# A change to a kernel

A Trainium2 kernel in raw Bass. Each change is traced through the code before it is run; then its result is given, and at the end why.

## The inputs

From the reference program:

~~~python
D_MODEL = 1024
BATCH = 1
SEQ = 1024
DEPTH = 1
DEC_BATCH = 1
DEC_SEQ = 64
PAST_LEN = 512
CHUNK = 64
QBLOCK = 128
EPS = 1e-6
MLA_HEADS = 8
Q_LORA = 256
KV_LORA = 128
NOPE_DIM = 64
ROPE_DIM = 32
V_DIM = 64
QK_DIM = NOPE_DIM + ROPE_DIM
ATT_WIDTH = MLA_HEADS * V_DIM
ROPE_BASE = 10000.0
GM_HEADS = 8
GM_HEAD_DIM = 64
GM_WIDTH = GM_HEADS * GM_HEAD_DIM
GM_CHUNK = 128
MIX_WIDTH = ATT_WIDTH + GM_WIDTH
IN_COLS = Q_LORA + KV_LORA + ROPE_DIM + 2 * GM_WIDTH
N_GROUPS = 4
EXPERTS_PER_GROUP = 8
N_EXPERTS = N_GROUPS * EXPERTS_PER_GROUP
TOP_K = 2
D_EXPERT = 256
MOE_BLOCK = 128
kernel_name = "hymba_mla_gmlp_hmoe_stream_step"
_drawn_inputs = setup_inputs
def setup_inputs(seed: int = 0) -> dict:
    key = jax.random.key(seed)
    ks = iter(jax.random.split(key, 40))
    def nrm(shape, scale):
        return jax.random.normal(next(ks), shape, jnp.float32) * scale
    def gain(shape):
        return 1.0 + nrm(shape, 0.02)
    L, D = DEPTH, D_MODEL
    return {
        "x_prompt": nrm((BATCH, SEQ, D), 1.0),
        "x_sample": nrm((DEC_BATCH, DEC_SEQ, D), 1.0),
        "cache_ckv": nrm((L, DEC_BATCH, PAST_LEN, KV_LORA), 1.0),
        "cache_krope": nrm((L, DEC_BATCH, PAST_LEN, ROPE_DIM), 1.0),
        "c_prompt": nrm((BATCH, D), 1.0),
        "c_sample": nrm((DEC_BATCH, D), 1.0),
        "w_ada": nrm((L, D, 6 * D), 0.3 * D ** -0.5),
        "b_ada": nrm((L, 6 * D), 0.01),
        "g_norm_mix": gain((L, D)),
        "w_in": nrm((L, D, IN_COLS), D ** -0.5),
        "g_q_lat": gain((L, Q_LORA)),
        "w_uq": nrm((L, Q_LORA, MLA_HEADS * QK_DIM), Q_LORA ** -0.5),
        "g_kv_lat": gain((L, KV_LORA)),
        "w_ukv": nrm((L, KV_LORA, MLA_HEADS * (NOPE_DIM + V_DIM)), KV_LORA ** -0.5),
        "g_qnorm": gain((L, QK_DIM)),
        "g_knorm": gain((L, QK_DIM)),
        "g_ln_v": gain((L, GM_WIDTH)),
        "b_ln_v": nrm((L, GM_WIDTH), 0.02),
        "w_spatial": nrm((L, GM_HEADS, GM_CHUNK, GM_CHUNK), GM_CHUNK ** -0.5),
        "b_spatial": gain((L, GM_HEADS, GM_CHUNK)),
        "g_out_attn": gain((L, ATT_WIDTH)),
        "g_out_gmlp": gain((L, GM_WIDTH)),
        "w_out": nrm((L, MIX_WIDTH, D), MIX_WIDTH ** -0.5),
        "g_norm_ffn": gain((L, D)),
        "w_router_group": nrm((L, D, N_GROUPS), D ** -0.5),
        "b_router_group": nrm((L, N_GROUPS), 0.01),
        "w_router_expert": nrm((L, D, N_EXPERTS), D ** -0.5),
        "b_router_expert": nrm((L, N_EXPERTS), 0.01),
        "w_gate_e": nrm((L, N_EXPERTS, D, D_EXPERT), D ** -0.5),
        "w_up_e": nrm((L, N_EXPERTS, D, D_EXPERT), D ** -0.5),
        "w_down_e": nrm((L, N_EXPERTS, D_EXPERT, D), D_EXPERT ** -0.5),
    }
def setup_inputs(seed=0):
    import zlib
    import numpy as np
    out = dict(_drawn_inputs(seed))
    spreads = {}
    factors = {'b_ada': 3.529,
     'g_q_lat': 8.0,
     'g_kv_lat': 7.297,
     'g_qnorm': 8.0,
     'g_knorm': 8.0,
     'g_ln_v': 2.8,
     'b_ln_v': 2.97,
     'b_spatial': 8.0,
     'g_out_attn': 8.0,
     'g_out_gmlp': 8.0,
     'g_norm_ffn': 8.0,
     'b_router_group': 8.0,
     'b_router_expert': 8.0}
    for name, (base, spread) in spreads.items():
        noise = np.random.default_rng([zlib.crc32(name.encode()), seed]).standard_normal(out[name].shape)
        drawn = base * np.exp(spread * noise) if base else spread * noise
        out[name] = __import__('jax').numpy.asarray(drawn.astype(out[name].dtype))
    for name, factor in factors.items():
        out[name] = (out[name] * factor).astype(out[name].dtype)
    return out
~~~

## The kernel

This version passes the check below. Parts that the changes do not touch are left out, as marked.

~~~python
from contextlib import ExitStack
import numpy as np
import concourse.bass as bass
from concourse import mybir
F32 = mybir.dt.float32
BF16 = mybir.dt.bfloat16
I32 = mybir.dt.int32
U32 = mybir.dt.uint32
ALU = mybir.AluOpType
ACT = mybir.ActivationFunctionType
AXX = mybir.AxisListType.X
P = 128
D = 1024
KD = D // P
NT = 8
SEQ = NT * P
DEC = 64
# ... lines 18 to 82 left out
        b, _, before = self.at[tag]
# ... lines 84 to 114 left out
def build_in(nc, a, o, ctx):
# ... lines 116 to 206 left out
    x_att = sb("x_att", [P, 2, D])
    late_base = cursor[0]
    tmp2 = sb("tmp2", [P, D])
    bc_next = sb("bc_next", [P, 3, D])
# ... lines 211 to 213 left out
    h2 = sb("h2", [P, D])
# ... lines 215 to 228 left out
    st2 = sb("st2", [P, 80])
# ... lines 230 to 388 left out
    s_rs = sem("reciprocal_roots_ready")
    act_step, dve_step, pool_step = (Signal(sem(f"{n}_step")) for n in ("act", "dve", "pool"))
# ... lines 391 to 394 left out
    LAST = len(seq) - 1
# ... lines 396 to 436 left out
    s_x2 = sem("residual_ready")
    s_x2sq = sem("residual_square_sum_ready")
    s_yfree = sem("out_projection_read")
    s_h2 = sem("ffn_input_ready")
# ... lines 441 to 445 left out
    s_st2 = {k: sem(f"stored_{k}") for k in ("x2_0", "x2_1", "h2")}
# ... lines 447 to 577 left out
    def store_residual(eng, s):
        t = seq[s]
        R = ROWS[t]
        eng.wait_ge(s_x2, s + 1 + (s == LAST))
        eng.dma_start(z_d[P * t:P * t + R], x_att[:R, s % 2]).then_inc(s_st2[f"x2_{s % 2}"], 16)
    def store_ffn_input(eng, s):
        t = seq[s]
        R = ROWS[t]
        eng.wait_ge(s_h2, s + 1)
        eng.dma_start(h2_d[P * t:P * t + R], h2[:R]).then_inc(s_st2["h2"], 16)
# ... lines 588 to 605 left out
    def _(sp):
# ... lines 607 to 700 left out
        for s, t in enumerate(seq):
# ... lines 702 to 707 left out
            if s >= 2:
                store_tail(sp, s - 2)
                sp.wait_ge(s_st2[f"x2_{s % 2}"], 16 * (s // 2))
            sp.dma_start(x_att[:R, s % 2], x_rows[t]).then_inc(s_ld2["x"][s % 2], 16)
# ... lines 712 to 755 left out
    def _(g):
        do = Serial(g, pool_step)
        do(g.memset(vecs[:], 0.0))
        g.sem_inc(s_const, 1)
        do(g.memset(ident[:], 0.0))
        do(g.affine_select(out=ident[:], in_=ident[:], compare_op=ALU.not_equal, fill=1.0, base=0, pattern=[[-1, P]], channel_multiplier=1))
        g.sem_inc(s_const, 1)
# ... lines 763 to 767 left out
        do(g.affine_select(out=tri[:], in_=tri[:], compare_op=ALU.is_gt, fill=0.0, base=0, pattern=[[1, P]], channel_multiplier=-1))
# ... lines 769 to 774 left out
                do(g.memset(start_of[:, group, r:r + 1], float(start)))
                do(g.memset(limit_of[:, group, r:r + 1], float(start + CAPS[r])))
        g.sem_inc(s_const, 1)
        n_roots = 0
        def rstd(dst, src):
            nonlocal n_roots
            n_roots += 1
            g.wait_ge(s_ms, n_roots)
            do(g.tensor_scalar(dst, src, EPS, None, ALU.add))
            g.tensor_tensor(dst, dst, mhalf[:dst.shape[0], 0:dst.shape[1]], ALU.pow).then_inc(s_rs, 1)
        rstd(st[:, 16:20], st[:, 8:12])
        rstd(st[:DEC, 2:3], st[:DEC, 0:1])
        for _ in early_keys:
            rstd(st[:P, 32:40], st[:P, 32:40])
        def tile_rows(kt):
            return DEC if kt == SAMPLE else P
        for i, t in enumerate(seq):
            R = ROWS[t]
            rstd(st[:R, 14:16], st[:R, 12:14])
            if i < LAST:
                r = ROWS[seq[i + 1]]
                n = (i + 1) % 2
                rstd(st[:r, 2 + n:3 + n], st[:r, n:n + 1])
            for kt in kvs(i):
                rstd(st[:tile_rows(kt), 32:40], st[:tile_rows(kt), 32:40])
            if i:
                rstd(st[:ROWS[seq[i - 1]], 41:42], st[:ROWS[seq[i - 1]], 41:42])
            if i == LAST:
                rstd(st[:P, 32:40], st[:P, 32:40])
            rstd(st[:R, 50:51], st[:R, 49:50])
            rstd(st[:R, 52:60], st[:R, 52:60])
        filled(g, ("q1", END))
        g.wait_ge(s_rs, n_roots)
        do(g.memset(first_rows[QK:KM, :], 0.0))
        do(g.memset(first_rows[QK:KM, 0:DEC], 1.0))
        def query_mask(s):
            t = seq[s]
            if s >= 2:
                g.wait_ge(s_heads, s - 1)
            g.wait_ge(s_rs, n_roots)
            g.tensor_scalar(qT[QK:KM, s % 2], bcast(first_rows[QK:KM].unsqueeze(1), [NT, H, P]),
                            ident[QK:KM, QK + t:QK + t + 1], None, ALU.mult).then_inc(s_qmask, 1)
        GT = g.tensor_tensor
        def total(out, a, b, c):
            tree = folded[:].rearrange("p (x y n) -> p x y n", x=a, y=b)
            half = c // 2
            do(GT(tree, out[1][:, :, :, 0:half], out[1][:, :, :, half:c], ALU.add))
            while half > 2:
                half //= 2
                do(GT(tree[:, :, :, 0:half], tree[:, :, :, 0:half], tree[:, :, :, half:2 * half], ALU.add))
            do(GT(out[0].unsqueeze(3), tree[:, :, :, 0:1], tree[:, :, :, 1:2], ALU.add))
        def expert_order():
            g.wait_ge(s_ranks, 1)
            do(GT(looked[:], ranked[:], bcast(by_place(expert_id[:]).unsqueeze(3), all4), ALU.mult))
            total((order_f[:].rearrange("p (g r) -> p g r", r=EG), looked[:].rearrange("p e g r -> p g r e")), NG, EG, EG)
            do(g.tensor_copy(order_i[:], order_f[:]))
            g.sem_inc(s_fold, 1)
        def early_bases():
            for table, out in ((start_of, base[:, 0, :]), (limit_of, limit[:])):
                do(GT(looked[:], ranked[:], bcast(table[:].unsqueeze(1), all4), ALU.mult))
                total((by_place(out), looked[:]), EG, NG, EG)
            for i in range(EARLY):
                do(GT(base[:, i + 1, :], base[:, i, :], early[:, 1, i, :], ALU.add))
            do(GT(rankb[:], base[:, 0:EARLY], early[:, 0], ALU.add))
            g.sem_inc(s_fold, 1)
        query_mask(1)
        do(g.memset(kT[QK:KM, 0, :], NEG))
        do(g.affine_select(out=kT[QK:KM, 0, :], in_=kT[QK:KM, 0, :], compare_op=ALU.is_ge, fill=0.0, base=-DEC, pattern=[[1, SEQ]], channel_multiplier=-P))
        do(g.affine_select(out=kT[QK:KM, 0, :], in_=kT[QK:KM, 0, :], compare_op=ALU.is_ge, fill=0.0, base=P - 1, pattern=[[-1, SEQ]], channel_multiplier=P))
        g.sem_inc(s_kmask, 1)
        rstd(st[:P, 41:42], st[:P, 41:42])
        for s, t in enumerate(seq):
            if s:
                r = ROWS[seq[s - 1]]
                rstd(st2[:r, 42:43], st2[:r, 42:43])
            if s >= 2:
                r = ROWS[seq[s - 2]]
                rstd(st2[:r, 41:42], st2[:r, 40:41])
            if 1 <= s < LAST:
                query_mask(s + 1)
# ... lines 855 to 861 stand in the diff
        g.wait_ge(s_st2["h2"], 16 * (LAST + 1))
        g.wait_ge(s_tab, 1)
        U = lambda idx: bass.IndirectOffsetOnAxis(idx.bitcast(U32), 0)
        def tokens(par, idx):
            g.indirect_dma_start(xg[:, par], None, h2_d, U(idx), bounds_check=TOK - 1, oob_is_err=False).then_inc(s_xg[par], 16)
        def rows_in(k, idx):
            g.indirect_dma_start(acc[:, (k + 2) % NG], None, z_d, U(idx), bounds_check=TOK - 1, oob_is_err=False).then_inc(s_acc[k], 16)
        def first_rows_out(k, idx):
            g.indirect_dma_start(z_d, U(idx), acc[:, (k + 2) % NG], None, bounds_check=TOK - 1, oob_is_err=False).then_inc(s_zsc[k], 16)
        def last_rows_out(k, prompt_idx, sample_idx):
            g.indirect_dma_start(y_p[0], U(prompt_idx), acc[:, (k + 2) % NG], None, bounds_check=SEQ - 1, oob_is_err=False).then_inc(s_ysc[k], 16)
            g.indirect_dma_start(y_s[0], U(sample_idx), acc[:, (k + 2) % NG], None, bounds_check=DEC - 1, oob_is_err=False).then_inc(s_ysc[k], 16)
        at = lambda kind, b: ids[:, kind, b:b + 1]
        def scattered(b):
            g.wait_ge(s_zsc[b % NG], 16 * (b // NG + 1))
        def residual_rows(m):
            if m >= NG:
                scattered(m - NG)
                g.wait_ge(s_ysc[m % NG], 32 * (m // NG))
            if m == 2:
                g.wait_ge(s_sums, 2)
            for b in range(max(0, m - NG + 1), m):
                if clashing(b, m):
                    scattered(b)
            rows_in(m % NG, at(TOKEN, m))
        def gathered_before(m):
            return max([m - 2] + [b + 1 for b in range(max(0, m - NG + 1), m) if clashing(b, m)])
        tokens(0, at(TOKEN, 0))
        tokens(1, at(TOKEN, 1))
        for i in range(2):
            g.wait_ge(s_st2[f"x2_{i}"], 16 * len(range(i, len(seq), 2)))
        for m in (0, 1):
            residual_rows(m)
        for b in (2, 3):
            g.wait_ge(s_xTp, b - 1)
            tokens(b % 2, at(TOKEN, b))
        g.wait_ge(s_tab, 2)
        for b in range(NU):
            if b + 4 < NU:
                g.wait_ge(s_xTp, b + 3)
                tokens(b % 2, at(TOKEN, b + 4))
            for m in range(2, NU):
                if gathered_before(m) == b:
                    residual_rows(m)
            g.wait_ge(s_sum, b + 1)
            first_rows_out(b % NG, at(FIRST, b))
            last_rows_out(b % NG, at(PROMPT_ROW, b), at(SAMPLE_ROW, b))
        g.wait_ge(s_tab, 3)
        n_ov = g.value_load(ovf_i[0:1, MAXOV:MAXOV + 1], min_val=0, max_val=MAXOV)
        for b in range(NU - NG, NU):
            scattered(b)
            g.wait_ge(s_ysc[b % NG], 32 * (b // NG + 1))
        n0 = pool_step.n
        uses0 = len(range(0, NU, NG))
        def overflow(j):
            g.wait_ge(s_xTp, j + NU)
            g.tensor_copy(gi[:].unsqueeze(2), ids[:, :, bass.ds(j + NU, 1)]).then_inc(pool_step.sem, 1)
            g.wait_ge(pool_step.sem, j + (n0 + 1))
            g.sem_inc(s_over, 1)
            tokens(0, gi[:, TOKEN:TOKEN + 1])
            rows_in(0, gi[:, TOKEN:TOKEN + 1])
            g.wait_ge(s_sum, j + (NU + 1))
            g.sem_inc(s_over, 1)
            first_rows_out(0, gi[:, FIRST:FIRST + 1])
            last_rows_out(0, gi[:, PROMPT_ROW:PROMPT_ROW + 1], gi[:, SAMPLE_ROW:SAMPLE_ROW + 1])
            g.wait_ge(s_zsc[0], j * 16 + 16 * (uses0 + 1))
            g.sem_inc(s_over, 1)
            g.wait_ge(s_ysc[0], j * 32 + 32 * (uses0 + 1))
            g.sem_inc(s_over, 1)
        def tables():
            g.wait_ge(s_tab, 5)
        overflow_blocks(g, n_ov, tables, overflow)
    @block.tensor
    def _(pe):
        mm = nc.tensor.matmul
        tr = lambda out, in_, r: nc.tensor.transpose(out, in_, ident[:r, :r])
        def ada(j):
            g, k = divmod(j, KD)
            pe.wait_ge(s_ada[j % 3], 16 * (j // 3 + 1))
            if j == 0:
# ... lines 942 to 1140 left out
        def h2T_(s):
            t = seq[s]
            R = ROWS[t]
            pe.wait_ge(s_h2, s + 1)
            for half in range(2):
                ps = b2.claim(pe, (f"h2T{half}", t))
                for j in range(4):
                    ins = tr(ps[:, j * P:j * P + R], h2[:R, (4 * half + j) * P:(4 * half + j + 1) * P], R)
# ... lines 1149 to 1159 left out
        def x2T_(s, half):
            pe.wait_ge(s_x2, s + 1 + (half if s == LAST else 0))
            ps = b2.claim(pe, (f"x2T{half}", seq[s]))
            for j in range(4):
                ins = tr(ps[:, j * P:(j + 1) * P], x_att[:, s % 2, (4 * half + j) * P:(4 * half + j + 1) * P], P)
# ... lines 1165 to 1376 left out
    def x2_squares(act, s, do, sig):
        R = ROWS[seq[s]]
        act.wait_ge(s_x2, s + 1)
        do(nc.scalar.activation(junk2[:R], x_att[:R, s % 2], ACT.Square, scale=D ** -0.5, accum_out=st2[:R, 40:41]), sig[id(s_x2sq)])
        act.sem_inc(s_ms, 1)
    @block.scalar
    def _(act):
        do = Serial(act, act_step)
        A = nc.scalar.activation
        sig = {id(x): Signal(x) for x in (s_ss, s_hTa, s_lat, s_sqk, s_u, s_gv, s_sqq, s_prob, s_x2sq)}
        rows = [(R_BADA, w["b_ada"][0].rearrange("(r n) -> r n", n=P), 48), (R_G1, w["g_norm_mix"][0].rearrange("(r n) -> r n", n=P), 8),
# ... lines 1388 to 1391 left out
        for r, src, k in rows:
# ... lines 1393 to 1403 left out
        def kv(kt):
# ... lines 1405 to 1417 left out
            act.sem_inc(s_sqk, 1)
# ... lines 1419 to 1422 left out
        def hT_half(i):
# ... lines 1424 to 1437 left out
            act.sem_inc(s_hTa, 1)
# ... lines 1439 to 1447 left out
        act.sem_inc(s_css, 1)
# ... lines 1449 to 1459 left out
        for i, t in enumerate(seq):
# ... lines 1461 to 1466 left out
            for rows, c in pieces:
                done(A(lat[:R, i % 2, c], rows, ACT.Copy), b1.free(("lat", t)))
            act.wait_ge(b1.free(("lat", t)), b1.at[("lat", t)][2] + len(pieces))
            act.sem_inc(s_lat, 1)
# ... lines 1471 to 1474 left out
            act.sem_inc(s_lss, 1)
# ... lines 1476 to 1485 left out
            for rows, c in pieces:
                done(A(u_sb[:R, i % 2, c], rows, ACT.Gelu_apprx_tanh), b1.free(("u", t)))
            act.wait_ge(b1.free(("u", t)), b1.at[("u", t)][2] + len(pieces))
            act.sem_inc(s_u, 1)
# ... lines 1490 to 1497 left out
            for rows, c in pieces:
                done(A(gv[:R, c], rows, ACT.Gelu_apprx_tanh), b1.free(("gv", t)))
            act.wait_ge(b1.free(("gv", t)), b1.at[("gv", t)][2] + len(pieces))
            act.sem_inc(s_gv, 1)
# ... lines 1502 to 1508 left out
            act.sem_inc(s_sqq, 1)
# ... lines 1510 to 1520 left out
        def prep(s):
            t = seq[s]
            for kt in key_tiles[t]:
# ... lines 1524 to 1526 left out
                act.sem_inc(s_keys, 1)
# ... lines 1528 to 1531 left out
            act.sem_inc(s_qkT, 1)
        def exps(s, h):
# ... lines 1534 to 1539 left out
            if n > 512:
                do(A(prob[:R, u % 2, 0:512], psum[bank][:R, :], ACT.Exp, bias=st2[:R, h:h + 1], accum_out=st2[:R, c:c + 1]))
                do(A(prob[:R, u % 2, 512:n], psum[bank + 1][:R, 0:n - 512], ACT.Exp, bias=st2[:R, h:h + 1], accum_out=st2[:R, c + 8:c + 9]), sig[id(s_prob)])
            else:
                do(A(prob[:R, u % 2, 0:n], psum[bank][:R, 0:n], ACT.Exp, bias=st2[:R, h:h + 1], accum_out=st2[:R, c:c + 1]), sig[id(s_prob)])
# ... lines 1545 to 1558 left out
        def router_exponentials(n, a, b):
# ... lines 1560 to 1562 left out
            act.sem_inc(s_ry, 1)
        def last_squares(half):
            c = slice(half * 512, (half + 1) * 512)
            act.wait_ge(s_x2, LAST + 1 + half)
            do(A(junk2[:, c], x_att[:, LAST % 2, c], ACT.Square, scale=D ** -0.5, accum_out=st2[:, 44 + half:45 + half]), sig[id(s_x2sq)])
        def turned(name, s):
# ... lines 1569 to 1574 left out
            act.sem_inc(s_turned, 1)
# ... lines 1576 to 1586 left out
        for v in range(2):
            act.wait_ge(s_gmp, v + 1)
            act.wait_ge(s_h2, LAST + 1)
            for half in range(2):
                do(A(gate_m[:, v, half * 512:(half + 1) * 512], psum[3 + 2 * v + half][:], ACT.Copy))
            act.sem_inc(s_gmr, 1)
# ... lines 1593 to 1631 left out
    def _(dve):
        do = Serial(dve, dve_step)
        V = nc.vector
        def signal(s):
            dve.sem_inc(s, 1)
        def rstd(n=[0], signalled=False):
            n[0] += 1
            if not signalled:
                dve.sem_inc(s_ms, 1)
            dve.wait_ge(s_rs, n[0])
# ... lines 1642 to 1669 left out
        def x_norm(i):
            R = ROWS[seq[i]]
            dve.wait_ge(s_ss, i + 1)
            rstd()
# ... lines 1674 to 1695 left out
        def kv(kt):
# ... lines 1697 to 1710 left out
            rstd()
# ... lines 1712 to 1721 left out
        rstd()
# ... lines 1723 to 1761 left out
        def mix(i):
# ... lines 1763 to 1773 left out
            else:
                rstd()
# ... lines 1776 to 1779 left out
        def mix_end():
            rstd(signalled=True)
            mix_scale(P)
        for i, t in enumerate(seq):
            R = ROWS[t]
            dve.wait_ge(s_lss, i + 1)
            rstd()
# ... lines 1787 to 1809 left out
            rstd()
# ... lines 1811 to 1821 left out
            rstd()
# ... lines 1823 to 1836 left out
        rows_a = [(gate_a, A2, B2), [bc_next[:, j] for j in range(3)]]
        rows_of = lambda s: rows_a[0 if seq[s] == SAMPLE else 1]
        def residual(s, half):
            R = ROWS[seq[s]]
            dve.wait_ge(s_y, 2 * s + half + 1)
            for rows, c in strips(psum[6], seq[s], 512):
                c = slice(half * 512 + c.start, half * 512 + c.stop)
                do(V.tensor_tensor(tmp2[:R, c], rows, rows_of(s)[0][:R, c], ALU.mult))
            signal(s_yfree)
            if half:
                dve.wait_ge(s_ld2["x"][s % 2], 16 * (s // 2 + 1))
                do(V.tensor_tensor(x_att[:R, s % 2], x_att[:R, s % 2], tmp2[:R], ALU.add))
                signal(s_x2)
        def last_residual(half):
# ... lines 1851 to 1855 left out
            do(V.tensor_tensor(x_att[:, p, c], x_att[:, p, c], tmp2[:, c], ALU.add))
            signal(s_x2)
            do(V.tensor_tensor(tmp2[:, c], x_att[:, p, c], rows_of(LAST)[1][:, c], ALU.mult))
        def last_norm(half):
            if half == 0:
                dve.wait_ge(s_st2["h2"], 16 * LAST)
            q, c = slice(half * P // 2, (half + 1) * P // 2), slice(half * 512, (half + 1) * 512)
            do(V.scalar_tensor_tensor(perm(h2[:])[:, q, :], tmp2[:, c].rearrange("p (q k) -> p q k", k=KD), st2[:, 48:49],
                                      rows_of(LAST)[2][:, c].rearrange("p (q k) -> p q k", k=KD), ALU.mult, ALU.add))
            if half:
                signal(s_h2)
        def tail_norm(s):
            R = ROWS[seq[s]]
            rstd(signalled=True)
            do(V.scalar_tensor_tensor(tmp2[:R], x_att[:R, s % 2], st2[:R, 41:42], rows_of(s)[1][:R], ALU.mult, ALU.mult))
            if s:
                dve.wait_ge(s_st2["h2"], 16 * s)
            do(V.tensor_tensor(perm(h2[:R]), tmp2[:R].rearrange("p (q k) -> p q k", k=KD), rows_of(s)[2][:R].rearrange("p (q k) -> p q k", k=KD), ALU.add))
            signal(s_h2)
# ... lines 1875 to 1897 left out
        def x2_logits(s):
# ... lines 1899 to 1903 left out
            last_read(STT(logits[:, s, :], ps[:, 0:NG + NE], st2[:, root:root + 1], rb[:], ALU.mult, ALU.add), tag, b2)
# ... lines 1905 to 1993 left out
        def row_max(s, h):
# ... lines 1995 to 1998 left out
            if n > 512:
                do(V.tensor_reduce(st2[:R, 8:9], psum[bank][:R, :], AXX, ALU.max))
                do(V.tensor_reduce(st2[:R, 9:10], psum[bank + 1][:R, 0:n - 512], AXX, ALU.max))
                do(V.tensor_scalar(st2[:R, h:h + 1], st2[:R, 8:9], st2[:R, 9:10], -1.0, ALU.max, ALU.mult))
            else:
                do(V.tensor_reduce(st2[:R, 8:9], psum[bank][:R, 0:n], AXX, ALU.max))
                do(V.tensor_scalar(st2[:R, h:h + 1], st2[:R, 8:9], -1.0, None, ALU.mult))
# ... lines 2006 to 2027 left out
        def attention_rows(s):
            t = seq[s]
            R, c = ROWS[t], sums(s)
            if t == SAMPLE:
                do(V.tensor_tensor(st2[:, c:c + 4], st2[:, c:c + 4], st2[:, c + 8:c + 12], ALU.add))
                do(V.reciprocal(st2[:, c:c + 4], st2[:, c:c + 4]))
            else:
                if nkeys(t) > 512:
                    do(V.tensor_tensor(st2[:R, c:c + 8], st2[:R, c:c + 8], st2[:R, c + 8:c + 16], ALU.add))
                do(V.reciprocal(st2[:R, c:c + 8], st2[:R, c:c + 8]))
            dve.wait_ge(s_heads, s + 1)
            if t == SAMPLE:
                for j in range(2):
                    rows = slice(j * DEC, (j + 1) * DEC)
                    do(V.tensor_tensor(attn[:R].rearrange("p (g j n) -> p g j n", j=2, n=VD)[:, :, j], psum[7][rows].rearrange("p (g j n) -> p g j n", j=2, n=VD)[:, :, j],
                                       bcast(st2[rows, c:c + 4].unsqueeze(2), [R, H // 2, VD]), ALU.mult))
            else:
                do(V.tensor_tensor(attn[:].rearrange("p (h n) -> p h n", n=VD), psum[7][:].rearrange("p (h n) -> p h n", n=VD),
                                   bcast(st2[:, c:c + 8].unsqueeze(2), [P, H, VD]), ALU.mult))
            signal(s_Ofree)
            do(V.tensor_tensor_reduce(junk_v2[:R], attn[:R], attn[:R], 1.0 / GW, 0.0, ALU.mult, ALU.add, st2[:R, 42:43]))
            signal(s_ms)
        def attention_scale(s):
            t = seq[s]
            R = ROWS[t]
            rstd(signalled=True)
            do(V.tensor_scalar(merged[:R, s % 2, 0:GW], attn[:R], st2[:R, 42:43], None, ALU.mult))
            dve.wait_ge(s_ld2["gm"][s % 2], 16 * (s // 2 + 1))
            signal(s_mrg)
        def rows_of_vectors(s, which):
            if s and which == 0:
                stored_keys(dve, key_order)
                dve.wait_ge(s_out1["q"], 16 * len(seq))
                dve.wait_ge(s_out1["gm"], 16 * len(seq))
                for par in range(2):
                    dve.wait_ge(s_out1[f"lat{par}"], 32 * len(range(par, len(seq), 2)))
            for j in (2 * which, 2 * which + 1):
                ps = b2.read(dve, ("bc", s, j))
                last_read(V.tensor_copy(rows_a[s][j // 2][:, (j % 2) * 512:(j % 2 + 1) * 512], ps[:]), ("bc", s, j), b2)
        def work(name, of, part):
            if name == "vectors":
                rows_of_vectors(of, part)
            if name == "W_out" and OUT_PARTS[part][2] == KD:
                residual(of, OUT_PARTS[part][0])
            if name == "h2T":
                h2T_(of)
            if name == "router":
                router(of)
            if name == "fold":
                fold()
            if name == "rankA":
                count_ranks()
        row_max(0, 0)
        row_max(0, 1)
        for s, h in STEPS:
            PT(s, h)
            if s and h == 3:
                mT_(s - 1)
            if next_step(s, h, 2):
                row_max(*next_step(s, h, 2))
            for job in beside(s, h):
                work(*job)
            if s == 0 and h == 1:
                mix(LAST)
            if s == 0 and h == 2:
                mix_end()
            if s and h == 0:
                attention_rows(s - 1)
            if s and h == 1:
                attention_scale(s - 1)
            if s >= 2 and h == 4:
                tail_norm(s - 2)
            if s == LAST and h == 1:
                pick_group(0, EARLY)
            if s == LAST and h == 2:
                first_expert(0, EARLY, 0)
            if s == LAST and h == 3:
                one_hots(0, EARLY, 0)
            if s == LAST and h == 5:
                pick_expert(0, EARLY, 1)
            if s == LAST and h == 7:
                sort_experts()
        attention_rows(LAST)
# ... lines 2111 to 2122 stand in the diff
        pick_expert(EARLY, LAST, 1)
        exponents(EARLY, LAST)
        last_residual(1)
        dve.wait_ge(s_ranks, 2)
        place(EARLY, LAST)
        code(EARLY, LAST)
        x2_logits(LAST)
        last_norm(0)
        last_norm(1)
        pick_group(LAST, TT9)
        pick_expert(LAST, TT9, 0)
        pick_expert(LAST, TT9, 1)
        dve.wait_ge(s_ranks, 3)
        place(LAST, TT9)
        code(LAST, TT9)
        exponents(LAST, TT9)
        weights(2, 0, LAST)
        dve.wait_ge(s_sums, 1)
        do(TS(ids[:, TOKEN, 0:NU], psum[7][:, 0:NU], -1.0, FAR, ALU.mult, ALU.add))
        signal(s_tab)
        do(TS(idf[:, 0:NU], psum[7][:, 0:NU], -1.0, FAR, ALU.mult, ALU.add))
        do(TS(key[:], rank[:], OVER - 0.5, 4 * OVER, ALU.is_gt, ALU.mult))
        do(TT(key[:], key[:], rm[:, 4:6, :], ALU.subtract))
        do(TT(key[:], key[:], rank[:], ALU.max))
        do(TT(vfirst[:, 0, :], key[:, 0, :], key[:, 1, :], ALU.is_lt))
        do(TT(vfirst[:, 0, :], vfirst[:, 0, :], vtok[:], ALU.mult))
        do(TT(vfirst[:, 1, :], vtok[:], vfirst[:, 0, :], ALU.subtract))
        def weighted(a, b):
            for i, v in enumerate((vfirst, wtok)):
                do(TT(Bw[:, :, a:b, i, :], unit_hot[:, :, a:b], bcast(v[:, :, a:b].unsqueeze(3), [P, 2, b - a, NU]), ALU.mult))
            signal(s_hot)
        weighted(0, EARLY)
        weights(3, LAST, TT9)
        weighted(EARLY, TT9)
        dve.wait_ge(s_ranks, 4)
        do(TT(cnt[:], base[:, EARLY, :], psum[2][:, 0:NE], ALU.add))
        signal(s_rcnt)
        def decode(cols, vf, weight):
            do(TS(ids[:, FIRST, cols], vf, -1.0, FAR, ALU.mult, ALU.add))
            do(TS(far[:, cols], vf, 0.5, FAR, ALU.is_gt, ALU.mult))
            do(TT(far[:, cols], far[:, cols], idf[:, cols], ALU.add))
            do(V.tensor_copy(ids[:, PROMPT_ROW, cols], far[:, cols]))
            do(TS(roww[:, 1, cols], idf[:, cols], SEQ - 0.5, None, ALU.is_lt))
            do(STT(far[:, cols], roww[:, 1, cols], 2 * FAR, far[:, cols], ALU.mult, ALU.add))
            do(TS(ids[:, SAMPLE_ROW, cols], far[:, cols], float(-SEQ), None, ALU.add))
            do(TT(roww[:, 0, cols], weight, roww[:, 1, cols], ALU.mult))
            do(TT(roww[:, 1, cols], weight, roww[:, 0, cols], ALU.subtract))
        def overflow_counts():
            do(TS(thr[:], iota_f[:, 0:MAXOV], float(P), None, ALU.mult))
            do(TT(cnt[:], cnt[:], limit[:], ALU.subtract))
            do(TT(cmp_[:], bcast(cnt[:].unsqueeze(2), [P, NE, MAXOV]), bcast(thr[:].unsqueeze(1), [P, NE, MAXOV]), ALU.is_gt))
            do(V.tensor_reduce(ovn[:, 0, :], cmp_[:], AXX, ALU.add))
            do(V.tensor_copy(ovn[:, 1, :], ovn[:, 0, :]))
        def overflow_ends():
            src, dst, k = 1, 2, 1
            while k < NE:
                do(V.tensor_copy(ovn[:, dst, 0:k], ovn[:, src, 0:k]))
                do(TT(ovn[:, dst, k:], ovn[:, src, k:], ovn[:, src, 0:NE - k], ALU.add))
                src, dst = dst, src
                k *= 2
            assert src == 2
            do(TT(ovn[:, 0, :], ovn[:, 2, :], ovn[:, 0, :], ALU.subtract))
            do(V.tensor_copy(ovf_i[:, MAXOV:MAXOV + 1], ovn[:, 2, NE - 1:NE]))
            signal(s_tab)
        def overflow_places():
            do(STT(limit[:], ovn[:, 0, :], float(P), limit[:], ALU.mult, ALU.subtract))
            for k in range(2):
                do(TT(bigs[:], E12[:, k], bcast(limit[:].unsqueeze(1), [P, TT9, NE]), ALU.mult))
                do(V.tensor_reduce(exk[:, k, :], bigs[:], AXX, ALU.add))
        def overflow_rows():
            do(TT(ovq[:], exk[:], rank[:], ALU.add))
            do(TS(exk[:], rank[:], OVER - 0.5, 2 * OVER, ALU.is_lt, ALU.mult))
            do(TT(ovq[:], ovq[:], exk[:], ALU.add))
            do(TS(ovq_i[:], ovq[:], -OVER, None, ALU.add))
            rows_and_units(ovq_i[:], 0, TT9)
        def overflow_hots(k):
            hot = bhot[:, k, :, 0, :]
            do(TT(onehot[:, k], bcast(iota_f[:].unsqueeze(1), [P, TT9, P]), bcast(at_f[:, 0, k, :].unsqueeze(2), [P, TT9, P]), ALU.is_equal))
            do(TT(hot, bcast(iota_f[:, 0:MAXOV].unsqueeze(1), [P, TT9, MAXOV]), bcast(at_f[:, 1, k, :].unsqueeze(2), [P, TT9, MAXOV]), ALU.is_equal))
            do(TT(bhot[:, k, :, 1, :], hot, bcast(vfirst[:, k, :].unsqueeze(2), [P, TT9, MAXOV]), ALU.mult))
# ... lines 2203 to 2316 left out
~~~

## The check

Each version is built for the chip and then run in the instruction-level simulator with its race detector on. The run must end, and the outputs must be finite and agree with the reference within bounds. A version can fail by a data race, a semaphore race, a deadlock, NaN or inf, wrong values, a read of memory that it has not written, or a refusal by the build. The simulator fills memory that was never written with NaN and refuses most reads of bytes that still belong to an earlier tile.

## Change 1, to the kernel above

~~~diff
--- before.py
+++ after.py
@@ -855,7 +855,16 @@
         expert_order()
         rstd(st2[:, 42:43], st2[:, 42:43])
         early_bases()
+        s, rows = LAST - 1, [bc_next[:, j].rearrange("p (q k) -> p q k", k=KD) for j in range(3)]
+        h2_rows = h2[:].rearrange("p (k q) -> p q k", q=P)
+        g.wait_ge(s_x2, s + 1)
+        g.wait_ge(s_st2["h2"], 16 * s)
+        do(GT(h2_rows, x_att[:, s % 2].rearrange("p (q k) -> p q k", k=KD), rows[1], ALU.mult))
         rstd(st2[:, 41:42], st2[:, 40:41])
+        g.wait_ge(s_rs, n_roots)
+        do(g.tensor_scalar(h2[:], h2[:], st2[:, 41:42], None, ALU.mult))
+        do(GT(h2_rows, h2_rows, rows[2], ALU.add))
+        g.sem_inc(s_h2, 1)
         g.wait_ge(s_x2sq, LAST + 2)
         do(g.tensor_scalar(st2[:, 48:49], st2[:, 44:45], st2[:, 45:46], EPS, ALU.add, ALU.add))
         g.tensor_tensor(st2[:, 48:49], st2[:, 48:49], mhalf[:, 0:1], ALU.pow).then_inc(s_tr, 1)
@@ -2111,12 +2120,12 @@
         attention_scale(LAST)
         mT_(LAST)
         exponents(0, EARLY)
+        residual(LAST - 1, 1)
         dve.wait_ge(s_fold, 4)
         place(0, EARLY)
-        residual(LAST - 1, 1)
         code(0, EARLY)
-        tail_norm(LAST - 1)
         last_residual(0)
+        rstd(signalled=True)
         x2_logits(LAST - 1)
         pick_group(EARLY, LAST)
         pick_expert(EARLY, LAST, 0)
~~~

### Trace

1. Hunk by hunk.
 - Pool hunk: after `early_bases()` it adds waits on `s_x2` and `s_st2["h2"]`, a multiply of `x_att[:, s % 2]` by `bc_next[:, 1]` into `h2`, a wait on `s_rs`, a scale by `st2[:, 41:42]`, an add of `bc_next[:, 2]`, and an increment of `s_h2`.
 - Vector hunk: `residual(LAST - 1, 1)` moves above the `s_fold` wait and `place(0, EARLY)`. `tail_norm(LAST - 1)` goes, and a bare `rstd(signalled=True)` follows `last_residual(0)`.

2. Sizes. `NT = 8` prompt tiles plus the sample give `TT9` = 9 tiles, so LAST = 8 and s = 7. The first root on Pool is `st[:DEC, 2:3]`, so `seq[0]` is the sample and tile 7 is a prompt tile with R = 128. Hence `rows_of(7)` is `bc_next`, as the new `rows` assumes.

3. Arithmetic. The old form was (x·root·rows[1]) + rows[2]; the new one is (x·rows[1])·root + rows[2], equal up to rounding. Shapes are [128, 128, 8] in the multiply and the add. The definition of `perm` is left out, but `last_norm` indexes it as [p, q, k], and `h2T_` takes contiguous column blocks `(4 * half + j) * P`, which fits `p (k q) -> p q k`. All operands are SBUF, so the Trainium skill's ban on GPSIMD touching PSUM is not met. Each core reads and writes its own partitions.

4. Is the root written before its read? `rstd(st2[:, 41:42], ...)` ends in an unserialised `.then_inc(s_rs, 1)`. `g.wait_ge(s_rs, n_roots)` follows, with the count already raised, and only these roots increment `s_rs`. The scale therefore sees the finished root. The three operations on `h2` each go through `do`, the form already used for dependent Pool chains such as the two `affine_select` calls on `kT`.

5. Is `x_att[:, 1]` ready? `s_x2` rises once per tile, and its 8th increment comes from `residual(7, 1)` after the final add. Pool waits for 8. `last_residual(0)` then writes slot 8 % 2 = 0, disjoint from slot 1. `bc_next` is filled at s = 1, long before that signal on the Vector queue.

6. Can Pool overwrite `h2` while tile 6 is read? The store is covered: `g.wait_ge(s_st2["h2"], 16 * s)` is 112, seven stores, tiles 0 to 6. The PE transposes of tile 6 have no direct wait. Vector's tail has no router or `h2T_` call, yet `pick_group` needs tile 6's logits; `x2_logits` is called there only for 7 and 8. Its `router` job must thus run inside the STEPS loop, and it depends on the transposes. That precedes `residual(7, 1)` and its signal. The job schedule is left out, but this chain holds.

7. `s_h2` now has two incrementers. Vector makes 1 to 7 (tiles 0 to 6). Pool makes the 8th after `s_x2` ≥ 8, which follows the 7th on Vector, and the store count of 112 implies it too. Vector's 9th follows `last_norm(0)`, which waits for `16 * LAST` = 128, eight stores; the eighth store waits `s_h2` ≥ 8. The increments form one chain, so no wait can be met by the wrong one.

8. Cycles. Pool posts both `s_fold` increments in `expert_order` and `early_bases` before its new waits, so Vector's wait for 4 does not depend on them. Pool's wait for `s_x2` 8 needs `residual(7, 1)`, now earlier on Vector. ACT's square sum needs the same signal and feeds `s_ms` for the root. Vector then waits for that root after `last_residual(0)`, which Pool does not need first. Pool's `s_x2sq` wait needs `last_residual(1)`; Vector reaches it after the root. Could PE issue the tile-7 projection behind something from `place`? Those PE lines are left out; nothing printed shows it.

9. Root counting on Vector: `tail_norm` consumed one `rstd(signalled=True)`, and one remains, before `x2_logits(LAST - 1)`, which scales by `st2[:, root]`. The counts stay aligned.

10. Later reuse of `h2` and `bc_next`: `last_norm(0)` waits on the 8th store, hence on all the Pool reads and writes. An overlay of `x_att` slot 1 guarded earlier is not printed.

11. Forecast: no printed line yields a fault. The riskiest new access is Pool's first write to `h2`; the store count of 112 and the `s_x2` wait for 8 close it. What remains uncertain is the omitted PE order and `perm`. The version is expected to pass.

Verdict before the run: it passes the check (chance of passing: 80 in 100).

### Result

The version passed the check. It also gave the right result on a Trainium2 chip.

## Why change 1 passed

A near version failed with a data race:

~~~text
RaceCondition: Single-core race (core 0)
READ(st2_121) without proper synchronization with prior op WRITE(st2_121) which is Pool instruction #267, but this READ is only synchronized with Pool instructions through #264.
Prior Instruction I-2040 :  PL TensorTensor wait:S[pool_step]>=178 out=[dt.float32@st2_121_set+41:[[80, 128], [1, 1]]] in=[dt.float32@st2_121_set+41:[[80, 128], [1, 1]], dt.float32@mhalf_61_set:[[8, 128], [1, 1]]] op=AluOpType.pow  update:S[reciprocal_roots_ready]++1
[cut]
~~~

From that version to this one:

~~~diff
--- before.py
+++ after.py
@@ -2126,4 +2126,5 @@
         code(0, EARLY)
         last_residual(0)
+        rstd(signalled=True)
         x2_logits(LAST - 1)
         pick_group(EARLY, LAST)
~~~

The change moves the FFN input of tile `LAST - 1` to Pool and takes `tail_norm(LAST - 1)` off Vector. That call held more than arithmetic: its `rstd(signalled=True)` made Vector wait on `s_rs` for the root that Pool writes into `st2[:, 41:42]`. Vector still needs that order, because `x2_logits(LAST - 1)` runs next and scales by `st2[:, root:root + 1]`. The bare `rstd(signalled=True)` after `last_residual(0)` keeps the wait, and keeps the count `n[0]` in step with Pool's `n_roots`.

The near version differs by that one line. Its message names Pool instruction #267, I-2040, a `pow` at `st2` offset 41 that raises `reciprocal_roots_ready`, and a read of `st2` synchronised with Pool only through #264. The message as shown is cut before the reader, and the line that sets `root` is left out; the reader is likely the logits scaling in `x2_logits(LAST - 1)`. The rule comes from the message and the code: a reader on another engine needs a wait that covers the producer's completion.

The new `h2` writes hold too: `g.wait_ge(s_st2["h2"], 16 * s)` is 112, seven stores, and `g.wait_ge(s_x2, s + 1)` is 8. Pool's scale reads the root after `g.wait_ge(s_rs, n_roots)`.

The trace in hindsight. The forecast was right. Step 9 decided it: the remaining `rstd(signalled=True)` stands before `x2_logits(LAST - 1)`, which reads the root. It spoke mainly of aligned counts and did not name the race that a missing wait would give; the near run shows that race at `st2` offset 41. Two details of the trace are false, though no conclusion rests on them. In step 2 the first root on Pool is `rstd(st[:, 16:20], st[:, 8:12])`, and `st[:DEC, 2:3]` is the second. In step 5 `s_x2` does not rise once for every tile: `last_residual` raises it twice for tile `LAST`, after the 8th increment. Step 3 rested on the left-out `perm`, step 6 on the left-out job schedule, step 8 on left-out PE lines, and step 10 left an unseen overlay open. The pass settles these doubts for the checker: no deadlock, race or wrong value arose, and the correct result on the chip supports the layout.

To carry over. When a step moves from one engine to another and its old call is deleted, list the waits inside that call and check which later reads on the old engine, such as a root used as a scalar, still depend on them.
